# A change to a kernel

A Trainium2 kernel in Tile. Each change is traced through the code before it is run; then its result is given, and at the end why.

## The inputs

From the reference program:

~~~python
D_MODEL = 1024
BATCH = 1
SEQ = 1024
DEPTH = 1
N_MEM = 256
EPS = 1e-6
SSD_D_INNER = D_MODEL
SSD_HEAD_DIM = 64
SSD_HEADS = SSD_D_INNER // SSD_HEAD_DIM
SSD_GROUPS = 4
SSD_HEADS_PER_GROUP = SSD_HEADS // SSD_GROUPS
SSD_STATE = 128
SSD_CONV = 4
SSD_CHUNK = 128
SSD_CONV_DIM = SSD_D_INNER + 2 * SSD_GROUPS * SSD_STATE
DIL_PAIRS = ((128, 1), (512, 4), (2048, 16))
DIL_HEADS_PER_GROUP = 4
DIL_HEAD_DIM = 64
DIL_HEADS = len(DIL_PAIRS) * DIL_HEADS_PER_GROUP
DIL_WIDTH = DIL_HEADS * DIL_HEAD_DIM
DIL_OUT_WIDTH = DIL_HEADS_PER_GROUP * DIL_HEAD_DIM
MEM_HEADS = 4
MEM_HEAD_DIM = 192
MEM_WIDTH = MEM_HEADS * MEM_HEAD_DIM
ROPE_THETA = 500000.0
ROPE_FRACTION = 4
PEER_HEADS = 8
PEER_N_KEYS = 128
PEER_EXPERTS = PEER_N_KEYS * PEER_N_KEYS
PEER_QUERY_DIM = 256
PEER_TOPK = 16
PEER_BLOCK = 64
N_BRANCHES = 3
OFF_Z = 0
OFF_XBC = OFF_Z + SSD_D_INNER
OFF_DT = OFF_XBC + SSD_CONV_DIM
OFF_DQ = OFF_DT + SSD_HEADS
OFF_DK = OFF_DQ + DIL_WIDTH
F32 = jnp.float32
~~~

The reference program's inputs, by name, type and shape:

~~~text
x: float32 [1, 1024, 1024]
mem: float32 [1, 256, 1024]
positions: int32 [1, 1024]
norm_mix_w: float32 [1, 1024]
w_in: float32 [1, 1024, 9232]
ssd_conv_w: float32 [1, 4, 2048]
ssd_conv_b: float32 [1, 2048]
ssd_dt_bias: float32 [1, 16]
ssd_a_log: float32 [1, 16]
ssd_d: float32 [1, 16]
ssd_norm_w: float32 [1, 1024]
dil_q_norm_w: float32 [1, 64]
dil_k_norm_w: float32 [1, 64]
mem_norm_w: float32 [1, 1024]
w_mem_kv: float32 [1, 1024, 1536]
mem_q_norm_w: float32 [1, 192]
mem_k_norm_w: float32 [1, 192]
w_ssd_br: float32 [1, 1024, 1024]
w_dil_br: float32 [1, 256, 1024]
w_mem_br: float32 [1, 768, 1024]
w_out: float32 [1, 1024, 1024]
norm_ffn_w: float32 [1, 1024]
peer_w_query: float32 [1, 1024, 2048]
peer_sub_keys: float32 [1, 8, 2, 128, 128]
peer_down: float32 [1, 16384, 1024]
peer_up: float32 [1, 16384, 1024]
~~~

## The kernel

This version passes the check below. Parts that the changes do not touch are left out, as marked.

~~~python
import math
from contextlib import ExitStack
import numpy as np
import concourse.bass as bass
import concourse.tile as tile
from concourse import mybir
from concourse._compat import with_exitstack
F32 = mybir.dt.float32
F32R = mybir.dt.float32r
I32 = mybir.dt.int32
U32 = mybir.dt.uint32
AF = mybir.ActivationFunctionType
ALU = mybir.AluOpType
AX = mybir.AxisListType
P = 128
D = 1024
S = 1024
HB = 512
NT = 4
NMEM = 256
EPS = 1e-6
OFF_Z = 0
OFF_XBC = 1024
OFF_DT = 3072
OFF_DQ = 3088
OFF_DK = OFF_DQ + 768
OFF_DV = OFF_DK + 768
OFF_MQ = OFF_DV + 768
OFF_GATE = OFF_MQ + 768
TOPK = 16
PAIRS = [(a, min(TOPK, TOPK // (a + 1))) for a in range(TOPK)]
NCAND = sum(n for _, n in PAIRS)
NEG = -1e30
SLAB = 528
C_ID, C_LE, C_GT, C_MCUR, C_MPREV, C_M3C, C_M3P, C_Q2 = 0, 128, 256, 384, 512, 640, 768, 896
C_SEL, C_INV = 1408, 1432
N_CST = 1440
K_ID, K_IOTA, N_KEEP = 0, 128, 256
V_MIX, V_FFN, V_MEM, V_SSD, V_CW, V_CB, V_D = 0, 8, 16, 24, 32, 96, 112
N_VEC = 120
R_DTB, R_ALOG, R_DQ, R_DK, R_MQ, R_MK = 0, 16, 32, 96, 160, 352
N_ROW = 544
# ... lines 43 to 50 left out
    c[:, C_MPREV:C_MPREV + P] = np.where(col >= row, 0.0, NEG)
    same = (row % 4) == (col % 4)
    c[:, C_M3C:C_M3C + P] = np.where(same & (col // 4 <= row // 4), 0.0, NEG)
    c[:, C_M3P:C_M3P + P] = np.where(same, 0.0, NEG)
    for r in range(4):
        for p in range(P):
            c[p, C_Q2 + r * P + 4 * (p % 32) + r] = 1.0
    for k in range(6):
        for p in range(P):
            c[p, C_SEL + k * 4 + (k * P + p) // 192] = 1.0
    c[:, C_INV:C_INV + 8] = np.exp(np.float32(-math.log(500000.0) * (2.0 / 16)) * np.arange(8, dtype=np.float32))
    keep = np.zeros((P, N_KEEP), np.float32)
    keep[:, K_ID:K_ID + P] = row == col
    keep[:, K_IOTA:K_IOTA + P] = col
    return c, keep
NA = 2
GATHERED = [t for t in range(8) if t % 4 < (4 - NA if t < 4 else NA)]
DENSE = [t for t in range(8) if t not in GATHERED]
ND = len(DENSE)
HEADS_A = [0, 1], [2, 3]
HEADS_B = [6, 7], [4, 5]
LAG = 6
AHEAD = 32
KEPT = 14
NSL = 21
URGENT = 300
EVAC = 300
G1, G2, G3, H1, H3, L1, L2, L3, WG = 2.2, 2.2, 2.2, 3.0, 2.0, 4.5, 4.5, 2.0, 6.0
POOLDOT = 300
ND_ROWS, NU_ROWS, PIN = 3, 3, 1
LOW = 0
NWR = 4
NWH = 3
NWORK = 14
GROUP = 4
WT = 16
@with_exitstack
def tile_hybrid_block(ctx: ExitStack, tc: tile.TileContext, keep_d, cst_d, vec_d, row_d, pos_d, xT_d, memT_d, w_in, w_mem_kv,
                      w_ssd_br, w_dil_br, w_mem_br, w_out, w_query, subk_d, down_d, up_d, downT_d, out, taps=None):
    nc = tc.nc
    count = [0]
    pe_us = [0.0]
    def pool(name, stack=ctx, space=None, side="left"):
        kw = {"space": space} if space else {}
        if space != bass.MemoryType.DRAM:
            kw.update(side=side, reuse_waits="tile")
        return stack.enter_context(tc.tile_pool(name=name, bufs=1, **kw))
    fixed = pool("fixed")
    gsmall = pool("gsmall")
    upool = pool("upool")
    wpool = pool("wpool")
    small = pool("small")
    rows4 = pool("rows4")
    dram = pool("dram", space=bass.MemoryType.DRAM)
    front_stack = ctx.enter_context(ExitStack())
    early_stack = front_stack.enter_context(ExitStack())
    ffix = pool("ffix", front_stack, side="right")
    fsmall = pool("fsmall", front_stack, side="right")
    slabs = pool("slabs", front_stack, side="right")
    psum = pool("psum", early_stack, space=bass.MemoryType.PSUM)
    psums = {"mm": (psum, 4), "s": (psum, 4)}
    def new(pl, shape, dt, tag, bufs):
        count[0] += 1
        return pl.tile(shape, dt, tag=tag, name=f"{tag}_{count[0]}", bufs=bufs)
    def slab(dt=F32, width=512):
        return new(slabs, [P, SLAB], dt, "slab", NSL)[:, :width]
    def work(dt=F32, width=512):
        return new(slabs, [P, SLAB], dt, "work", NWORK)[:, :width]
    def uslab(dt=F32, width=512):
        return new(upool, [P, 512], dt, "uslab", 16)[:, :width]
    def tiny(n, dt=F32, tag="tiny", bufs=12):
        return new(small, [P, 64], dt, tag, bufs)[:, :n]
    def tiny2(n, dt=F32, tag="tiny2", bufs=6):
        return new(fsmall if tag in ("tiny2", "dt") else small, [P, 128 if tag == "tiny2" else n], dt, tag, bufs)[:, :n]
    def gtiny(n, dt, tag, bufs):
        return new(gsmall, [P, n], dt, tag, bufs)[:, :n]
    def bank(tag):
        pl, bufs = psums[tag]
        return new(pl, [P, 512], F32, tag, bufs)
    def big_ps():
        return bank("mm")
    def ps():
        return bank("s")
    def cost(ap, rate):
        n = 1
        for x in ap.shape[1:]:
            n *= x
        pe_us[0] += rate * max(n, 64) / 2400.0
    def mm(o, lhsT, rhs, **kw):
        cost(o, 4 if rhs.dtype == F32 else 1)
        nc.tensor.matmul(o, lhsT, rhs, **kw)
    def tr(o, x, i):
        cost(o, 2)
        nc.tensor.transpose(o, x, i)
    def tap(name, index, ap):
        if taps and name in taps:
            nc.sync.dma_start(taps[name][index], ap)
    keep = fixed.tile([P, N_KEEP], F32, name="keep")
    nc.sync.dma_start(keep, keep_d)
    vec = fixed.tile([P, N_VEC], F32, name="vec")
# ... lines 151 to 153 left out
    cst = ffix.tile([P, N_CST], F32, name="cst")
    nc.sync.dma_start(cst, cst_d)
    row = ffix.tile([P, N_ROW], F32, name="row")
    nc.sync.dma_start(row, row_d.partition_broadcast(P))
    pos_i = ffix.tile([P, 8], I32, name="pos_i")
# ... lines 159 to 161 left out
    ones = ffix.tile([P, P], F32, name="ones")
    nc.gpsimd.memset(ones, 1.0)
    last_w = [None]
    def after_weights():
        return tc.issue_after(last_w[0].ins) if last_w[0] is not None else ExitStack()
    def par(*jobs):
        alive = {i: 0.0 for i in range(len(jobs))}
        got = [None] * len(jobs)
        while alive:
            i = min(alive, key=alive.get)
# ... lines 172 to 179 left out
    def some(gen, n):
        for _ in range(n):
            if next(gen, "end") == "end":
                return
            yield
    def chain(*gens):
        got = []
        for g in gens:
            got.append((yield from g))
        return got
    def rsqrt(src, n, mul, add):
        x = tiny(n)
        nc.vector.tensor_scalar(out=x, in0=src, scalar1=mul, scalar2=add, op0=ALU.mult, op1=ALU.add)
        i = tiny(n, I32)
        nc.vector.tensor_scalar(out=i, in0=x.bitcast(I32), scalar1=1, scalar2=None, op0=ALU.logical_shift_right)
        y = tiny(n)
        nc.vector.tensor_scalar(out=y.bitcast(I32), in0=i, scalar1=-1.0, scalar2=float(0x5F3759DF), op0=ALU.mult, op1=ALU.add)
        t = tiny(n)
        for _ in range(3):
            nc.vector.scalar_tensor_tensor(t, y, -0.5, y, op0=ALU.mult, op1=ALU.mult)
            nc.vector.tensor_tensor(out=t, in0=t, in1=x, op=ALU.mult)
            nc.vector.scalar_tensor_tensor(y, t, 1.5, y, op0=ALU.add, op1=ALU.mult)
        return y
    def split(src, hi, lo):
        nc.scalar.copy(hi, src)
        nc.vector.tensor_tensor(out=lo, in0=src, in1=hi.bitcast(F32), op=ALU.subtract)
    def rms_bcast(chunks, ntile, inv_n, eps):
        w = ntile * P
        wide = ps()
        for k, c in enumerate(chunks):
            s = work(width=w)
            nc.scalar.activation(out=s, in_=c, func=AF.Square)
            mm(wide[0:1, 0:w], ones[:, 0:1], s, start=k == 0, stop=k == len(chunks) - 1)
        s = work(width=w)[0:1, :]
        nc.scalar.copy(s, wide[0:1, 0:w])
        ss = ps()
        for i in range(ntile):
            tr(ss[:, i:i + 1], s[:, i * P:(i + 1) * P], ident[0:1, 0:1])
        r = rsqrt(ss[:, 0:ntile], ntile, inv_n, eps)
        b = ps()
        for i in range(ntile):
            mm(b[:, i * P:(i + 1) * P], r[:, i:i + 1].to_broadcast([P, P]), ident, start=True, stop=True)
        return b[:, 0:w]
    def weight_block(w, cols, k0, nk):
        width = sum(n for _, n in cols)
        def block(dt, tag, bufs):
            return new(wpool, [P, 512], dt, tag, bufs)[:, 0:nk * width].rearrange("p (k c) -> p k c", k=nk)
        raw = block(F32, "wraw", NWR)
        at = 0
        for c0, n in cols:
            last_w[0] = nc.sync.dma_start(raw[:, :, at:at + n],
                                          w[k0 * P:(k0 + nk) * P, c0:c0 + n].rearrange("(k p) c -> p k c", p=P))
            at += n
        hi, lo = block(F32R, "whi", NWH), block(F32R, "wlo", NWH)
        with tc.high_priority(offset=URGENT):
            split(raw, hi, lo)
        return hi, lo
    def mm_feat(w, cols, nk, act, evac, before_last=None):
        starts = [c0 + at for c0, n in cols for at in range(0, n, P)]
        wide = 4 if psums["mm"][1] == 4 else 2
        for c0 in range(0, len(starts), wide):
            group = starts[c0:c0 + wide]
            now = []
            for x in group:
                if now and now[-1][0] + now[-1][1] == x:
                    now[-1] = (now[-1][0], now[-1][1] + P)
                else:
                    now.append((x, P))
            step = 4 // len(group)
            acc = [big_ps() for _ in group]
            for k0 in range(0, nk, step):
                hi, lo = weight_block(w, now, k0, step)
                for c in range(len(group)):
                    for k in range(step):
                        ah, al = act[k0 + k]
                        first, last = k0 + k == 0, k0 + k == nk - 1
                        h, l = hi[:, k, c * P:(c + 1) * P], lo[:, k, c * P:(c + 1) * P]
                        mm(acc[c], h, ah, start=first, stop=False)
                        mm(acc[c], h, al, start=False, stop=False)
                        mm(acc[c], l, ah, start=False, stop=last)
                yield
                if before_last and k0 + 2 * step == nk:
                    before_last()
            for c in range(len(group)):
                with tc.high_priority(offset=EVAC):
                    evac(c0 + c, acc[c])
    def mm_tok(w, cols, nk, act, pick, ntile, evac):
# ... lines 267 to 269 left out
        for k0 in range(0, nk, step):
            hi, lo = weight_block(w, cols, k0, step)
            for i in range(ntile):
                for k in range(step):
                    ah, al = pick(act[k0 + k][0], i), pick(act[k0 + k][1], i)
                    first, last = k0 + k == 0, k0 + k == nk - 1
                    o = acc[i // per][:, i % per, :]
                    mm(o, ah, hi[:, k, :], start=first and i % per == 0, stop=False, skip_group_check=True)
                    mm(o, ah, lo[:, k, :], start=False, stop=False, skip_group_check=True)
                    mm(o, al, hi[:, k, :], start=False, stop=last, skip_group_check=True)
            yield
        for n in range(ntile // per):
            with tc.high_priority(offset=EVAC):
                evac(n, acc[n])
    def natural(ap, i):
        return ap[:, i * P:(i + 1) * P]
    def by4(ap, i):
        return ap[:, i:HB:4]
    picks = [natural, by4, by4]
    cos16 = ffix.tile([P, 8, 16], F32, name="cos16")
    sin16 = ffix.tile([P, 8, 16], F32, name="sin16")
# ... lines 291 to 293 left out
    a3 = ang.rearrange("p (t f) -> p t f", f=8)
    nc.vector.tensor_copy(a3, cst[:, C_INV:C_INV + 8].unsqueeze(1).to_broadcast([P, 8, 8]))
    nc.vector.tensor_tensor(out=a3, in0=a3, in1=pos_f.unsqueeze(2).to_broadcast([P, 8, 8]), op=ALU.mult)
    turns = tiny(64)
    nc.vector.tensor_scalar(out=turns, in0=ang, scalar1=1.0 / (2 * math.pi), scalar2=12582912.0, op0=ALU.mult, op1=ALU.add)
    nc.vector.tensor_scalar(out=turns, in0=turns, scalar1=12582912.0, scalar2=None, op0=ALU.subtract)
    c1 = 6.28125
    c2 = 0.00193500518798828125
# ... lines 302 to 307 left out
    PI = 3.1415925
    for src, dst, at in ((quarter, cos16, 0), (ang, sin16, 8)):
        nc.vector.tensor_scalar(out=src, in0=src, scalar1=PI, scalar2=-PI, op0=ALU.min, op1=ALU.max)
        nc.scalar.activation(out=dst[:, :, at:at + 8], in_=src.rearrange("p (t f) -> p t f", f=8), func=AF.Sin)
    nc.vector.tensor_copy(cos16[:, :, 8:16], cos16[:, :, 0:8])
    nc.vector.tensor_scalar(out=sin16[:, :, 0:8], in0=sin16[:, :, 8:16], scalar1=-1.0, scalar2=None, op0=ALU.mult)
    cw = ffix.tile([P, 80], F32, name="cw")
    nc.vector.tensor_scalar(out=cw, in0=vec[:, V_CW:V_CW + 80], scalar1=0.5, scalar2=None, op0=ALU.mult)
    a_neg = ffix.tile([P, 16], F32, name="a_neg")
    nc.scalar.activation(out=a_neg, in_=row[:, R_ALOG:R_ALOG + 16], func=AF.Exp)
    nc.vector.tensor_scalar(out=a_neg, in0=a_neg, scalar1=-1.0, scalar2=None, op0=ALU.mult)
    mqk = ffix.tile([P, 192], F32, name="mqk")
    nc.vector.tensor_tensor(out=mqk, in0=row[:, R_MQ:R_MQ + 192], in1=row[:, R_MK:R_MK + 192], op=ALU.mult)
    halo = ffix.tile([P, 16, 3], F32, name="halo")
    state = ffix.tile([P, 4, 256], F32, name="state")
    nc.gpsimd.memset(halo, 0.0)
    nc.gpsimd.memset(state, 0.0)
    def norm_u(src_d, t0, width, vcol):
        xs = []
        for k in range(8):
            x = slab(width=width)
            with after_weights():
                nc.sync.dma_start(x, src_d[k * P:(k + 1) * P, t0:t0 + width])
            xs.append(x)
        b = rms_bcast(xs, width // P, 1.0 / D, EPS)
        for k in range(8):
            nc.vector.scalar_tensor_tensor(xs[k], xs[k], vec[:, vcol + k:vcol + k + 1], b, op0=ALU.mult, op1=ALU.mult)
        return xs
    def split_u(xs):
        u = []
        for x in xs:
            hi, lo = uslab(F32R), uslab(F32R)
            split(x, hi, lo)
            u.append((hi, lo))
        return u
    y_park = dram.tile([2, 16, P, HB], F32, name="y_park")
    Y_AT = [0, 8, 10]
    Y_N = [8, 2, 6]
    W_BR = [w_ssd_br, w_dil_br, w_mem_br]
    def park_y(hf, b, k, y):
        nc.sync.dma_start(y_park[hf, Y_AT[b] + k], y)
    def gated(hf, u, q, b, merged):
        gate = [None] * 4
        def take_gate(c, p):
            gate[c] = slab()
            nc.scalar.activation(out=gate[c], in_=p, func=AF.Tanh, scale=0.5)
        def take_branch(c, p):
            if merged[4 * q + c] is None:
                merged[4 * q + c] = gate[c]
                nc.vector.scalar_tensor_tensor(gate[c], gate[c], 1.0, p, op0=ALU.add, op1=ALU.mult)
            else:
                nc.vector.scalar_tensor_tensor(gate[c], gate[c], 1.0, p, op0=ALU.add, op1=ALU.mult)
                m = merged[4 * q + c]
                nc.gpsimd.tensor_tensor(out=m, in0=m, in1=gate[c], op=ALU.add)
# ... lines 362 to 365 left out
        def __init__(self, n, chunk, loads=True):
            self.n, self.chunk, self.loads = n, chunk, loads
            self.raw, self.done = {}, {}
        def fetch(self, k):
            if k < self.n and k not in self.raw:
                self.raw[k] = slab()
                with after_weights():
                    nc.sync.dma_start(self.raw[k], self.chunk(k))
        def prepare(self, k=0):
            if k < self.n and k not in self.done:
                if self.loads:
                    self.fetch(k)
                hi, lo = slab(F32R), slab(F32R)
                split(self.raw[k] if self.loads else self.chunk(k), hi, lo)
                self.done[k] = hi, lo
                if self.loads:
                    self.fetch(k + 1)
                    self.fetch(k + 2)
        def __getitem__(self, k):
            self.prepare(k)
            self.prepare(k + 1)
            return self.done[k]
    def ssd_dt(hf, u):
        raw = new(wpool, [P, 128], F32, "wdt", 1)
# ... lines 390 to 462 left out
        def take_z(c, pst):
            sz[c] = slab()
            nc.scalar.activation(out=sz[c], in_=pst, func=AF.Tanh, scale=0.5)
            nc.vector.scalar_tensor_tensor(sz[c], sz[c], 1.0, pst, op0=ALU.add, op1=ALU.mult)
        yield from mm_feat(w_in, [(OFF_Z + 256 * g, 256)], 8, u, take_z)
        return xbc, sz
    def ssd_scan(hf, g, dts, proj):
# ... lines 470 to 472 left out
        for c in range(NT):
# ... lines 474 to 481 left out
            nc.vector.tensor_tensor(out=xd[:, 0:256].rearrange("p (h d) -> p h d", h=4), in0=tp[:, 0:256].rearrange("p (h d) -> p h d", h=4),
                                    in1=dt[:, hs].unsqueeze(2).to_broadcast([P, 4, 64]), op=ALU.mult)
            nc.vector.tensor_tensor(out=xd[:, 256:512].rearrange("p (h d) -> p h d", h=4), in0=xd[:, 0:256].rearrange("p (h d) -> p h d", h=4),
                                    in1=dec[:, hs].unsqueeze(2).to_broadcast([P, 4, 64]), op=ALU.mult)
            btok = new(fsmall, [P, 256], F32, "btok", 2)
            nc.scalar.copy(btok[:, 0:128], tp[:, 256:384])
            G = work()
            G3 = G.rearrange("p (h s) -> p h s", h=4)
            nc.gpsimd.tensor_tensor(out=G3, in0=le.unsqueeze(1).to_broadcast([P, 4, P]),
                                    in1=da[:, hs].unsqueeze(2).to_broadcast([P, 4, P]), op=ALU.mult)
            sg = ps()
            mm(sg, gt, G, start=True, stop=True)
            L = work()
            nc.scalar.activation(out=L, in_=sg, func=AF.Exp)
            nc.vector.tensor_tensor(out=btok[:, 128:256], in0=tp[:, 384:512], in1=le, op=ALU.mult)
            L3 = L.rearrange("p (h s) -> p h s", h=4)
            nc.vector.tensor_tensor(out=L3, in0=L3, in1=btok[:, 128:256].unsqueeze(1).to_broadcast([P, 4, P]), op=ALU.mult)
            yp = ps()
            mm(yp[:, 256:512], cT[:, cols], state[:, g, :], start=True, stop=True, skip_group_check=True)
            for h in range(4):
                mm(yp[:, h * 64:(h + 1) * 64], L3[:, h, :], xd[:, h * 64:(h + 1) * 64], start=True, stop=True, skip_group_check=True)
            yt = G[:, 0:256]
            nc.vector.tensor_tensor(out=yt.rearrange("p (h d) -> p h d", h=4), in0=yp[:, 256:512].rearrange("p (h d) -> p h d", h=4),
                                    in1=dec[:, 128 + c * 16 + 4 * g:128 + c * 16 + 4 * g + 4].unsqueeze(2).to_broadcast([P, 4, 64]), op=ALU.mult)
            nc.vector.tensor_tensor(out=yt, in0=yt, in1=yp[:, 0:256], op=ALU.add)
            sp = ps()
# ... lines 508 to 511 left out
            tot = dec[:, 64 + c * 16 + 4 * g:64 + c * 16 + 4 * g + 4]
            nc.gpsimd.tensor_tensor(out=st3, in0=st3, in1=tot.unsqueeze(2).to_broadcast([P, 4, 64]), op=ALU.mult)
            nc.vector.tensor_tensor(out=state[:, g, :], in0=state[:, g, :], in1=sp[:, 0:256], op=ALU.add)
            for q in range(2):
# ... lines 516 to 521 left out
        for q in range(2):
            nc.vector.scalar_tensor_tensor(y[q], y[q], vec[:, V_SSD + 2 * g + q:V_SSD + 2 * g + q + 1], b, op0=ALU.mult, op1=ALU.mult)
            tap("yssd", (slice((2 * g + q) * P, (2 * g + q + 1) * P), slice(hf * HB, hf * HB + HB)), y[q])
            park_y(hf, 0, 2 * g + q, y[q])
    kv = {}
    kv_park = dram.tile([3, P, 4, 512], F32, name="kv_park")
    def dil_project(hf, u, g):
        qk = [None] * NT
        ss = tiny(32)
        def take_qk(i, pst):
            qk[i] = slab()
            nc.scalar.copy(qk[i], pst[:, 0, :])
            sq = slab()
            nc.scalar.activation(out=sq, in_=pst[:, 0, :], func=AF.Square)
            nc.vector.tensor_reduce(out=ss[:, i * 8:(i + 1) * 8], in_=sq.rearrange("p (h d) -> p h d", d=64), axis=AX.X, op=ALU.add)
        yield from mm_tok(w_in, [(OFF_DQ + 256 * g, 256), (OFF_DK + 256 * g, 256)], 8, u, natural, NT, take_qk)
        r = rsqrt(ss, 32, 1.0 / 64, EPS)
        for i in range(NT):
            q3 = qk[i].rearrange("p (h d) -> p h d", d=64)
            nc.vector.tensor_tensor(out=q3, in0=q3, in1=r[:, i * 8:(i + 1) * 8].unsqueeze(2).to_broadcast([P, 8, 64]), op=ALU.mult)
            for j, rr in ((0, R_DQ), (1, R_DK)):
                nc.gpsimd.tensor_tensor(out=q3[:, 4 * j:4 * j + 4, :], in0=q3[:, 4 * j:4 * j + 4, :],
                                        in1=row[:, rr:rr + 64].unsqueeze(1).to_broadcast([P, 4, 64]), op=ALU.mult)
            a = tiny2(128).rearrange("p (h d) -> p h d", d=16)
            b = tiny2(128).rearrange("p (h d) -> p h d", d=16)
            tt = hf * NT + i
            nc.gpsimd.tensor_tensor(out=b[:, :, 0:8], in0=q3[:, :, 8:16], in1=sin16[:, tt, 0:8].unsqueeze(1).to_broadcast([P, 8, 8]), op=ALU.mult)
            nc.gpsimd.tensor_tensor(out=b[:, :, 8:16], in0=q3[:, :, 0:8], in1=sin16[:, tt, 8:16].unsqueeze(1).to_broadcast([P, 8, 8]), op=ALU.mult)
            nc.vector.tensor_tensor(out=a, in0=q3[:, :, 0:16], in1=cos16[:, tt, :].unsqueeze(1).to_broadcast([P, 8, 16]), op=ALU.mult)
            nc.vector.tensor_tensor(out=q3[:, :, 0:16], in0=a, in1=b, op=ALU.add)
        vs = [slab(), slab()]
        def take_v(n, pst):
            nc.scalar.copy(vs[n], pst)
        yield from mm_tok(w_in, [(OFF_DV + 256 * g, 256)], 8, u, picks[g], NT, take_v)
        qkT = []
        for ch in range(4):
            tp = ps()
            for i in range(NT):
                tr(tp[:, i * P:(i + 1) * P], qk[i][:, ch * P:(ch + 1) * P], ident)
            dst = slab()
            nc.scalar.copy(dst, tp)
            qkT.append(dst)
            yield
        for i in range(NT):
            kv[hf, g, i] = ([picks[g](k, i) for k in qkT[2:4]], vs[i // 2][:, (i % 2) * 256:(i % 2) * 256 + 256])
        if hf == 0:
            if g:
                for n, t in enumerate(qkT[2:4] + vs):
                    nc.sync.dma_start(kv_park[g, :, n, :], t)
            else:
                for n in range(2):
                    nc.sync.dma_start(kv_park[0, :, 0, n * P:(n + 1) * P], kv[0, 0, NT - 1][0][n])
                nc.sync.dma_start(kv_park[0, :, 0, 256:512], kv[0, 0, NT - 1][1])
        return qkT[0:2]
    def kv_load(g):
        ts = []
        for n in range(4 if g else 1):
            t = slab()
            with after_weights():
                nc.sync.dma_start(t, kv_park[g, :, n, :])
            ts.append(t)
        if g == 0:
            kv[0, 0, "last"] = ([ts[0][:, 0:128], ts[0][:, 128:256]], ts[0][:, 256:512])
        else:
            for i in range(NT):
                kv[0, g, i] = ([picks[g](k, i) for k in ts[0:2]], ts[2 + i // 2][:, (i % 2) * 256:(i % 2) * 256 + 256])
    def unit(hf, g, i, qT, st):
        blocks = [kv[hf, g, i]]
        if g == 0:
            if i > 0:
                blocks.append(kv[hf, g, i - 1])
            elif hf > 0:
                blocks.append(kv[0, 0, "last"])
        elif hf > 0:
            blocks.append(kv[hf - 1, g, i])
        nb = len(blocks)
        nk = nb * P
        mask = cst[:, (C_M3C if g == 2 else C_MCUR):][:, 0:nk]
        pr = [work(), work()]
        nm = tiny(4)
        for hp in range(2):
            sp = ps()
            rows = slice(64 * hp, 64 * hp + 64)
            for hh in range(2):
                for n, (kT, _) in enumerate(blocks):
                    mm(sp[:, hh * 256 + n * P:hh * 256 + (n + 1) * P], picks[g](qT[hh], i)[rows], kT[hh][rows], start=True, stop=True)
            for hh in range(2):
                h = 2 * hh + hp
# ... lines 610 to 638 left out
        for s, o, eng in ((a, 0, nc.vector), (b, 4, nc.gpsimd)):
# ... lines 640 to 646 left out
    def states():
        two = [work(width=528), work(width=528)]
        return [two[i // 2][:, (i % 2) * 264:(i % 2) * 264 + 264] for i in range(NT)]
    def dil_units(hf, g, qT, other):
        if hf:
            kv_load(g)
        st = states()
        for i in range(NT):
            unit(hf, g, i, qT, st[i])
            if other:
                join(other[i], st[i])
            yield
        return other or st
    def dil_order(st1):
        nat = states()
        for n in range(NT):
            pp = ps()
            for r in range(4):
                mm(pp[:, 0:264], cst[32 * n:32 * n + 32, C_Q2 + r * P:C_Q2 + (r + 1) * P], st1[r][32 * n:32 * n + 32, :],
                   start=r == 0, stop=r == 3, tile_position=(32 * n, 0))
            nc.scalar.copy(nat[n], pp[:, 0:264])
        return nat
# ... lines 669 to 689 left out
    mem_park = dram.tile([2, 3, P, 512], F32, name="mem_park")
# ... lines 691 to 700 left out
            def take_v(i, pst):
                nc.scalar.copy(s[1][:, 256:512] if i == 0 else s[2][:, 0:256], pst[:, 0, 0:256])
                nc.scalar.copy(s[2][:, 256 + i * P:256 + (i + 1) * P], pst[:, 0, 256:384])
            def take_k(i, pst):
                nc.scalar.copy(mk[i][:, 0:384], pst[:, 0, :])
# ... lines 706 to 725 left out
    PIECES = [[(0, 0, 128, 0), (1, 0, 64, 128)], [(2, 0, 128, 256), (1, 64, 64, 192)]]
# ... lines 727 to 737 left out
        def take(c, pst):
            qm[c] = slab()
            nc.scalar.copy(qm[c], pst)
            sq = slab()
            nc.scalar.activation(out=sq, in_=qm[c], func=AF.Square)
            at = C_SEL + 4 * (3 * j + c) + 2 * j
            mm(wide[0:2, :], cst[:, at:at + 2], sq, start=c == 0, stop=c == 2)
# ... lines 745 to 801 left out
    h_park = dram.tile([S, D], F32, name="h_park")
    hn_park = dram.tile([S, D], F32, name="hn_park")
    hnT_park = dram.tile([8, P, NA * P], F32, name="hnT_park")
# ... lines 805 to 808 left out
            def take(c, pst):
                k = 4 * q + c
                h[k] = slab()
                with after_weights():
                    nc.sync.dma_start(h[k], xT_d[k * P:(k + 1) * P, t0:t0 + HB])
                nc.vector.scalar_tensor_tensor(h[k], pst, 0.5, h[k], op0=ALU.mult, op1=ALU.add)
                tap("h", (slice(k * P, (k + 1) * P), slice(t0, t0 + HB)), h[k])
            yield from mm_feat(w_out, [(q * 512, 512)], 8, Splitter(8, lambda k: merged[k], False), take)
        def park(chunks, dst, tiles):
            for i in tiles:
                for q in range(2):
                    tp = ps()
                    for c in range(4):
                        tr(tp[:, c * P:(c + 1) * P], chunks[4 * q + c][:, i * P:(i + 1) * P], ident)
                    s = work()
                    nc.scalar.copy(s, tp)
                    nc.sync.dma_start(dst[t0 + i * P:t0 + (i + 1) * P, q * 512:(q + 1) * 512], s)
                yield
        b = rms_bcast(h, NT, 1.0 / D, EPS)
        hn = []
# ... lines 829 to 839 left out
        yield from park(hs, hn_park, [i for i in range(NT) if hf * NT + i in GATHERED])
        yield from park(h, h_park, range(NT))
        return hn
    def top16(x, v, ix):
        nc.vector.max(out=v[:, 0:8], in_=x)
        nc.vector.max_index(out=ix[:, 0:8], in_max=v[:, 0:8], in_values=x)
        nc.vector.match_replace(out=x, in_to_replace=v[:, 0:8], in_values=x, imm_value=-3e38)
        nc.vector.max(out=v[:, 8:16], in_=x)
        nc.vector.max_index(out=ix[:, 8:16], in_max=v[:, 8:16], in_values=x)
# ... lines 849 to 886 left out
    sc_park = dram.tile([8, 4, P, 512], F32, name="sc_park")
    scored = set()
    def route(hf, hn, aside):
        def project(qd):
            qT = [None] * 4
            def take(c, pst):
                qT[c] = slab()
                nc.scalar.copy(qT[c], pst)
            sk = slab()
            with after_weights():
                nc.sync.dma_start(sk, subk_d[:, qd * 512:(qd + 1) * 512])
            yield from mm_feat(w_query, [(qd * 512, 512)], 8, hn, take)
            return qT, sk
        def scores(qd, got):
            qT, sk = got
            for i in range(NT):
                sp = ps()
                for c in range(4):
                    mm(sp[:, c * P:(c + 1) * P], qT[c][:, i * P:(i + 1) * P], sk[:, c * P:(c + 1) * P], start=True, stop=True)
                sc = slab()
                nc.scalar.copy(sc, sp)
                nc.sync.dma_start(sc_park[hf * NT + i, qd], sc)
                scored.add((hf * NT + i, qd))
                yield
        got = yield from project(0)
        for qd in range(4):
            if qd == 1:
                aside()
            if qd < 3:
                _, got = yield from par((scores(qd, got), NT), (project(qd + 1), 8))
            else:
                yield from scores(qd, got)
    def heads(first, later):
        found = {}
        for tt, qd in [(t, q) for q in range(4) for t in first] + [(t, q) for t in later for q in range(4)]:
            while (tt, qd) not in scored:
                yield IDLE
            if qd == 0:
# ... lines 925 to 927 left out
            for _ in two_heads(qd, sc, *found[tt]):
                yield paces["heads" if tt in first else "later"]
            if qd == 3:
                expert, gate = found[tt][0], softmax_of(tt, *found[tt])
                if tt in GATHERED:
                    queue.append((tt, *slots_for_gather(expert, gate)))
                else:
                    routed[tt] = expert, gate
    def softmax_of(tt, expert, top):
        t3 = top.rearrange("p (h k) -> p h k", h=8)
        gate = gtiny(P, F32, "gate", 4)
        g3 = gate.rearrange("p (h k) -> p h k", h=8)
        nc.vector.tensor_tensor(out=g3, in0=t3, in1=t3[:, :, 0:1].to_broadcast([P, 8, 16]), op=ALU.subtract)
        nc.scalar.activation(out=gate, in_=gate, func=AF.Exp)
        s = tiny(8)
        nc.vector.tensor_reduce(out=s, in_=g3, axis=AX.X, op=ALU.add)
        nc.vector.reciprocal(s, s)
        nc.vector.tensor_tensor(out=g3, in0=g3, in1=s.unsqueeze(2).to_broadcast([P, 8, 16]), op=ALU.mult)
        tap("expert", (slice(tt * P, (tt + 1) * P),), expert)
        tap("gate", (slice(tt * P, (tt + 1) * P),), gate)
        return gate
    def slots_for_gather(expert, gate):
        ids = gtiny(2 * P, I32, "ids", 3)
        nc.vector.tensor_copy(ids[:, 0:128], expert)
        tp = ps()
        tr(tp[:, 0:128], expert, ident)
        nc.vector.tensor_copy(ids[:, 128:256], tp[:, 0:128])
        return ids, gate
    zpad = [rows4.tile([P, 4, 4, 32], F32, name=f"zpad{i}") for i in range(2)]
    for z in zpad:
        nc.gpsimd.memset(z, 0.0)
    def row4(tag, bufs):
        return new(rows4, [P, D], F32, tag, bufs)
    def pinned(ins):
        if PIN:
            tc.keep_in_program_order(ins)
    def dots(tt, ids, gate):
        tok = slice(tt * P, (tt + 1) * P)
        hn = row4("rowd", ND_ROWS + 1)
        nc.sync.dma_start(hn, hn_park[tok, :])
        act = gtiny(P, F32, "act", 2)
        late = []
        def dot(j, r):
            for i, x in late:
                pinned(nc.scalar.activation(out=x, in_=x, func=AF.Copy, accum_out=act[:, i:i + 1]))
            late.clear()
            if tt < NT and j % POOLDOT == POOLDOT - 1:
                pinned(nc.gpsimd.tensor_tensor(out=r, in0=r, in1=hn, op=ALU.mult))
                late.append((j, r))
            else:
                pinned(nc.vector.tensor_tensor_reduce(out=r, in0=r, in1=hn, scale=1.0, scalar=0.0, op0=ALU.mult, op1=ALU.add,
                                                      accum_out=act[:, j:j + 1]))
        rows = []
        for j in range(128):
            r = row4("rowd", ND_ROWS + 1)
            nc.gpsimd.indirect_dma_start(out=r, out_offset=None, in_=down_d,
                                         in_offset=bass.IndirectOffsetOnAxis(ap=ids[:, j:j + 1], axis=0))
            rows.append((j, r))
            if len(rows) == ND_ROWS:
                dot(*rows.pop(0))
            yield
        for x in rows:
            dot(*x)
        for i, x in late:
            nc.scalar.activation(out=x, in_=x, func=AF.Copy, accum_out=act[:, i:i + 1])
        coef = gtiny(P, F32, "coef", 2)
        nc.scalar.activation(out=coef, in_=act, func=AF.Gelu)
        nc.vector.tensor_tensor(out=coef, in0=coef, in1=gate, op=ALU.mult)
        tap("coef", (tok,), coef)
        tp = ps()
        tr(tp[:, 0:128], coef, ident)
        cT = gtiny(P, F32, "coefT", 2)
        nc.vector.tensor_copy(cT, tp[:, 0:128])
        ready.append((tt, ids, cT))
    def ups(tt, ids, cT):
        tok = slice(tt * P, (tt + 1) * P)
        c3 = cT.rearrange("p (q j) -> p q j", q=4)
        up = new(up_pool[0], [P, D], F32, "up", 1)
        rows = []
        def diagonal(q, s):
            at = 32 * q + 4 * s
            return zpad[s % 2].rearrange("p j q c -> p (j q c)")[:, at:at + 3 * 129 + 1:129]
        def add(s, jj, q, r):
            if jj == 0 and q == 0:
                for p in range(4):
                    nc.gpsimd.memset(diagonal(p, (s - 2) % 8), 0.0)
                for p in range(4):
                    nc.vector.tensor_copy(diagonal(p, s), c3[:, p, 4 * s:4 * s + 4])
            for hh in range(2):
                x = nc.tensor.matmul(up[32 * q:32 * q + 32, hh * 512:(hh + 1) * 512], zpad[s % 2][:, jj, q, :], r[:, hh * 512:(hh + 1) * 512],
                                     start=s == 0 and jj == 0, stop=s == 7 and jj == 3, tile_position=(0, 32 * q), skip_group_check=True)
                if hh == 0:
                    pinned(x)
            pe_us[0] += 0.41
        for s in range(8):
            for jj in range(4):
                for q in range(4):
                    t = 32 * q + 4 * s + jj
                    r = row4("rowu", NU_ROWS)
                    nc.gpsimd.indirect_dma_start(out=r, out_offset=None, in_=up_d,
                                                 in_offset=bass.IndirectOffsetOnAxis(ap=ids[:, 128 + t:129 + t], axis=0))
                    rows.append((s, jj, q, r))
                    if len(rows) == NU_ROWS:
                        add(*rows.pop(0))
                    yield
        for x in rows:
            add(*x)
        h = row4("rowu", NU_ROWS)
        nc.sync.dma_start(h, h_park[tok, :])
        nc.vector.tensor_tensor(out=h, in0=h, in1=up, op=ALU.add)
        nc.sync.dma_start(out[tok, :], h)
    NB = ND * P // WT
    w_park = dram.tile([NB, P, P, WT], F32, name="w_park")
    def gates_of(d, expert, gate, alloc, ps, hot, stage_of):
        t, slots = alloc(), alloc()
        ei = gtiny(P, I32, "ei", 1)
        nc.vector.tensor_copy(ei, expert)
        nc.vector.tensor_scalar(out=ei, in0=ei, scalar1=7, scalar2=None, op0=ALU.logical_shift_right)
        nc.vector.tensor_copy(t[:, 0:128], ei)
        nc.vector.scalar_tensor_tensor(t[:, 128:256], t[:, 0:128], -128.0, expert, op0=ALU.mult, op1=ALU.add)
        nc.scalar.copy(t[:, 256:384].bitcast(F32R), gate)
        nc.vector.tensor_tensor(out=t[:, 384:512], in0=gate, in1=t[:, 256:384], op=ALU.subtract)
        tp = ps()
        for n in range(4):
            tr(tp[:, n * P:(n + 1) * P], t[:, n * P:(n + 1) * P], ident)
        nc.scalar.copy(slots, tp)
        yield
        sl = slots.rearrange("p (n t) -> p n t", n=4)
        iota4 = iota.unsqueeze(1).to_broadcast([P, 4, P])
        for b in range(P // WT):
            stage = stage_of(b)
            for t4 in range(WT // 4):
                t0 = b * WT + t4 * 4
                def of(n):
                    return sl[:, n, t0:t0 + 4].unsqueeze(2).to_broadcast([P, 4, P])
                o2, oh, ol = (hot(n).rearrange("p (t c) -> p t c", t=4) for n in range(3))
                nc.vector.tensor_tensor(out=o2, in0=iota4, in1=of(1), op=ALU.is_equal)
                nc.vector.tensor_tensor(out=oh, in0=iota4, in1=of(0), op=ALU.is_equal)
                nc.gpsimd.tensor_tensor(out=ol, in0=oh.bitcast(F32), in1=of(3), op=ALU.mult)
                for tq in range(4):
                    nc.scalar.activation(out=oh[:, tq, :], in_=oh[:, tq, :].bitcast(F32), func=AF.Copy, scale=sl[:, 2, t0 + tq:t0 + tq + 1])
# ... lines 1069 to 1078 left out
    def dense(hn, dpool):
        NW = ND * P
        def dslab(dt=F32):
            return new(dpool, [P, NW], dt, "coef", 16)
        acc = []
        for n, tt in enumerate(DENSE):
# ... lines 1085 to 1088 left out
        for k in range(8):
            x = dslab()[:, 0:NA * P]
            with after_weights():
                nc.sync.dma_start(x, hnT_park[k])
            split(x, hn[k][0][:, 0:NA * P], hn[k][1][:, 0:NA * P])
        def hidden(c):
            p = ps()[:, 0:NW]
            for k0 in (0, 4):
                raw = new(wpool, [P, 512], F32, "wraw", NWR)
                last_w[0] = nc.sync.dma_start(raw.rearrange("p (k e) -> p k e", k=4), downT_d[c][:, k0:k0 + 4, :])
                hi, lo = new(wpool, [P, 512], F32R, "whi", NWH), new(wpool, [P, 512], F32R, "wlo", NWH)
                split(raw, hi, lo)
                for k in range(4):
                    ah, al = hn[k0 + k]
                    h, l = natural(hi, k), natural(lo, k)
                    mm(p, h, ah, start=k0 + k == 0, stop=False)
                    mm(p, h, al, start=False, stop=False)
                    mm(p, l, ah, start=False, stop=k0 + k == 7)
            g = dslab() if LAG < c < KEPT else new(dpool, [P, NW], F32, "g", LAG + 1)
            nc.scalar.activation(out=g, in_=p, func=AF.Gelu)
            if KEPT <= c < AHEAD:
                nc.sync.dma_start(g_park[c], g)
            return g
        def parked(c):
            g = new(dpool, [P, NW], F32, "g", LAG + 1)
            nc.sync.dma_start(g, g_park[c])
            return g
        ahead = {}
        g_park = dram.tile([P, P, NW], F32, name="g_park")
        def begin():
            for c in [*range(LAG + 1, AHEAD), *range(LAG + 1)]:
                g = hidden(c)
                if c < KEPT:
                    ahead[c] = g
                yield
        def gates():
# ... lines 1125 to 1127 left out
            def hot(n):
                step[0] += n == 0
                return hots[:, 3 * (step[0] % 2) + n, :]
            for d, tt in enumerate(DENSE):
                if tt >= NT:
                    while tt not in routed:
                        next(sides[-1][0])
                        yield
                    yield from gates_of(d, *routed[tt], dslab, big_ps, hot, lambda b: [(0, P, stages[:, b % 2])])
        paces.update(gather=G3, heads=H3, later=L3)
        yield from par((gates(), 66), (begin(), AHEAD))
        wbig = [None]
        def product(c):
            g = ahead.pop(c)
            if c % 8 == 0:
                wbig[0] = new(dpool, [P, NB, 8, WT], F32, "wbig", 2)
                last_w[0] = nc.sync.dma_start(wbig[0], w_park[:, :, c:c + 8, :].rearrange("b p c t -> p b c t"))
            g3 = g.rearrange("p (b t) -> p b t", t=WT)
            nc.vector.tensor_tensor(out=g3, in0=g3, in1=wbig[0][:, :, c % 8, :], op=ALU.mult)
            hi, lo = dslab(F32R), dslab(F32R)
            split(g, hi, lo)
            return hi, lo
        for c0 in range(0, P, GROUP):
            coef = [None] * GROUP
            for dh in range(2):
                o = [big_ps() for _ in range(ND)]
                for j in range(GROUP):
                    c = c0 + j
                    if dh == 0:
                        if KEPT <= c + LAG < P:
                            ahead[c + LAG] = (parked if c + LAG < AHEAD else hidden)(c + LAG)
                        coef[j] = product(c)
                    raw = new(wpool, [P, 512], F32, "wraw", NWR)
                    last_w[0] = nc.sync.dma_start(raw, up_d[c * P:(c + 1) * P, dh * 512:(dh + 1) * 512])
                    hi = new(wpool, [P, 512], F32R, "whi", NWH)
                    lo = new(wpool, [P, 512], F32R, "wlo", NWH)
                    split(raw, hi, lo)
                    ch, cl = coef[j]
                    for n in range(ND):
                        mm(o[n], natural(ch, n), hi, start=j == 0, stop=False)
                        mm(o[n], natural(ch, n), lo, start=False, stop=False)
                        mm(o[n], natural(cl, n), hi, start=False, stop=j == GROUP - 1)
                    yield
                for n in range(ND):
                    a = acc[n][:, dh * 512:(dh + 1) * 512]
                    nc.vector.tensor_tensor(out=a, in0=a, in1=o[n], op=ALU.add)
        for n, tt in enumerate(DENSE):
            nc.sync.dma_start(out[tt * P:(tt + 1) * P, :], acc[n])
    def ssd(hf, u, last):
        dts, proj = yield from chain(ssd_dt(hf, u), ssd_proj(hf, u, 0))
        for g in range(4):
            beside = (ssd_proj(hf, u, g + 1), 12) if g < 3 else last
            _, proj = yield from par((ssd_scan(hf, g, dts, proj), 4), beside)
        return proj
    def attend(hf, u, mp):
        _, mp = yield from par((mem_units(hf, 0, mp), 6), (mem_proj(hf, u, 1), 8))
        _, q1 = yield from par((mem_units(hf, 1, mp), 6), (dil_project(hf, u, 1), 16))
        st, q2 = yield from par((dil_units(hf, 1, q1, None), 4), (dil_project(hf, u, 2), 16))
        _, q0 = yield from par((dil_units(hf, 2, q2, st), 4), (dil_project(hf, u, 0), 16))
        return q0, dil_order(st)
    def front(hf, u, before):
        merged = [None] * 8
        mp = (yield from ssd(hf, u, (chain(*before, mem_proj(hf, u, 0)), 8 + 34 * len(before))))[-1]
        q0, nat = yield from attend(hf, u, mp)
        yield from par((dil_close(hf, q0, nat), 4), (gated(hf, u, 0, 0, merged), 16))
        if hf:
            early.append(early_gates())
            paces.update(gather=G2, later=L2)
            sides.append([early[0], pe_us[0]])
        for q, b in ((0, 2), (0, 1), (1, 0), (1, 2), (1, 1)):
            yield from gated(hf, u, q, b, merged)
        kv.clear()
        return merged
    queue, ready, routed = [], [], {}
    paces = {}
    IDLE = 1.0
    sides = []
    def early_gates():
        def stage_of(b):
            return [(32 * k, 32, work().rearrange("p (c t) -> p c t", t=WT)) for k in range(4)]
        for d, tt in enumerate(DENSE):
            if tt < NT:
                while tt not in routed:
                    yield IDLE
                for _ in gates_of(d, *routed[tt], work, ps, lambda n: work(F32R), stage_of):
                    yield paces["gates"]
    def gathers():
        works = [(queue, dots, []), (ready, ups, [])]
        while True:
            idle = True
            for todo, job, now in works:
                if not now and todo and (job is dots or up_pool):
                    now.append(job(*todo.pop(0)))
                if now:
                    idle = False
                    if next(now[0], "end") == "end":
                        now.pop()
                    yield paces["gather"]
            if idle:
                yield IDLE
    def main():
        u = split_u(norm_u(xT_d, 0, HB, V_MIX))
        merged = yield from front(0, u, [mem_prepare()])
        del u
        hn = yield from close(0, merged)
        xs = []
        paces.update(gather=G1, heads=H1, later=L1, gates=WG)
        sides.append([heads(*HEADS_A), pe_us[0]])
        yield from route(0, hn, lambda: xs.extend(norm_u(xT_d, HB, HB, V_MIX)))
        del hn
        sides.append([gathers(), pe_us[0]])
        u = split_u(xs)
        early_stack.close()
        later = pool("later_ps", front_stack, space=bass.MemoryType.PSUM)
        psums.update(mm=(later, 4), s=(later, 2))
        up_pool.append(pool("up_pool", space=bass.MemoryType.PSUM, side="right"))
        merged = yield from front(1, u, [])
        del u, xs
        hn = yield from close(1, merged)
        while len(routed) < NA:
            next(sides[0][0])
        for _ in early[0]:
            pass
        sides.append([heads(*HEADS_B), pe_us[0]])
        yield from route(1, hn, lambda: None)
        front_stack.close()
        last = pool("last_ps", space=bass.MemoryType.PSUM)
        psums.update(mm=(last, 4), s=(last, 2))
        yield from dense(hn, pool("dpool", side="right"))
    up_pool, early = [], []
    for _ in main():
# ... lines 1259 to 1267 left out
    while busy:
        busy = any([next(side[0], IDLE) != IDLE for side in sides]) or queue or ready
def _layout(inp):
    def f(a):
        return np.ascontiguousarray(a)
    def per(v, n):
        return np.asarray(v).reshape(n, P).T
    cst, keep = shape_constants()
    vec = np.concatenate(
        [per(inp["norm_mix_w"][0], 8), per(inp["norm_ffn_w"][0], 8), per(inp["mem_norm_w"][0], 8), per(inp["ssd_norm_w"][0], 8),
         np.asarray(inp["ssd_conv_w"][0]).reshape(4, 16, P).transpose(2, 1, 0).reshape(P, 64), per(inp["ssd_conv_b"][0], 16),
         per(np.repeat(np.asarray(inp["ssd_d"][0]), 64), 8)], axis=1)
    rows = np.concatenate([np.asarray(inp[n][0]) for n in
                           ("ssd_dt_bias", "ssd_a_log", "dil_q_norm_w", "dil_k_norm_w", "mem_q_norm_w", "mem_k_norm_w")])
    down = np.asarray(inp["peer_down"][0])
# ... lines 1283 to 1291 left out
def kernel(**inputs):
# ... lines 1293 to 1296 left out
    for name, a in _layout(inputs).items():
        arrays[f"in_{name}_dram"] = a
        args.append(nc.dram_tensor(f"in_{name}_dram", a.shape, mybir.dt.from_np(a.dtype), kind="ExternalInput").ap())
    args.append(nc.dram_tensor("out_0_dram", (S, D), F32, kind="ExternalOutput").ap())
# ... lines 1301 to 1305 left out
~~~

## The check

Each version is built for the chip and then run in the instruction-level simulator with its race detector on. The run must end, and the outputs must be finite and agree with the reference within bounds. A version can fail by a data race, a semaphore race, a deadlock, NaN or inf, wrong values, a read of memory that it has not written, or a refusal by the build. The simulator fills memory that was never written with NaN and refuses most reads of bytes that still belong to an earlier tile. Tile gives a tile its slot at its first write; tiles of one tag take their slots in the order in which the code first writes them, while other ready work may be reordered; a deadlock over slots is found when the kernel is built.

## Change 1, to the kernel above

~~~diff
--- before.py
+++ after.py
@@ -69,15 +69,15 @@
 ND = len(DENSE)
 HEADS_A = [0, 1], [2, 3]
 HEADS_B = [6, 7], [4, 5]
-LAG = 6
+LAG = 4
 AHEAD = 32
 KEPT = 14
-NSL = 21
+NSL = 19
 URGENT = 300
 EVAC = 300
 G1, G2, G3, H1, H3, L1, L2, L3, WG = 2.2, 2.2, 2.2, 3.0, 2.0, 4.5, 4.5, 2.0, 6.0
 POOLDOT = 300
-ND_ROWS, NU_ROWS, PIN = 3, 3, 1
+ND_ROWS, NU_ROWS, PIN = 4, 3, 1
 LOW = 0
 NWR = 4
 NWH = 3
~~~

### Trace

1. The diff has one hunk with three edits.
 - `LAG` 6→4. It sets the depth of tag `g` (`LAG + 1`, 7→5), the test `LAG < c < KEPT` in `hidden`, both ranges in `begin`, and the prefetch index `c + LAG` in `dense`.
 - `NSL` 21→19. It sets the slots of tag `slab` in pool `slabs` (`[P, 528]` F32, right side).
 - `ND_ROWS` 3→4. It sets the depth of the `rows` list in `dots` and the slots of `rowd` (`ND_ROWS + 1`, 4→5, each `[P, 1024]` F32).

2. `ND_ROWS`. The `hn` row takes one `rowd` slot for the whole job. In the loop, j=0, 1, 2 fill three rows. At j=3 `len(rows) == ND_ROWS`, so `dot(*rows.pop(0))` follows, leaving three. At j=4 a fourth row is gathered and row 1 is dotted. Live at the peak: `hn` + 4 = 5, which equals the new slot count. At j=127 three rows remain and `for x in rows: dot(*x)` drains them. `POOLDOT` is 300, so `j % 300 == 299` never holds for j < 128 and `late` stays empty. Closed.

3. Space. `rowd` grows by 1024·4 = 4096 bytes per partition. `slab` shrinks by 2·528·4 = 4224 bytes while the front pools live. After `front_stack.close()`, `dpool` has two `g` tiles fewer: NW = ND·P, and `GATHERED` is t = 0, 1, 4, 5, so `DENSE` is 2, 3, 6, 7, ND = 4, NW = 512, 2048 bytes each, 4096 bytes saved. Neither phase grows. Closed.

4. `NSL` = 19. `norm_u` holds 8 slabs; `close` holds `merged`, `h` and Splitter pairs. Its body, `gated` and several `slab()` users are only partly printed, so the peak cannot be formed. This stays open; an overflow there would show as a slot deadlock.

5. `LAG` and the keys of `ahead`. `begin` walks `[*range(5, 32), *range(5)]` and keeps c < 14, so the keys are 0..13. c = 14..31 go to `g_park`. The product loop fills `ahead[c + 4]` when `KEPT <= c + LAG`, first at c = 10 with key 14, through `parked`. At c = 28 the key is 32, through `hidden`. At c = 123 it is 127, and beyond that the test `< P` stops. Every `ahead.pop(c)` has its key. Tag `g` at c = 10 and later holds c..c+4, at most 5 tiles in 5 slots. Closed for `g`.

6. Which slots do the kept tiles use? `g = dslab() if LAG < c < KEPT else new(dpool, ..., "g", LAG + 1)`. Now c = 5..13 satisfy the test: nine tiles go to tag `coef`, which still has `16` slots. With LAG 6 they were c = 7..13, seven tiles. c = 0..4 use the five `g` slots.

7. Does the first product group still fit in `coef`? At c0 = 0, dh = 0, each j runs `coef[j] = product(c)`, and `product` does `hi, lo = dslab(F32R), dslab(F32R)`. Four products take 8 slots. None may be released in dh = 0, because dh = 1 reads `ch, cl = coef[j]` again. Kept tiles 5..13 are read next only by `product(5)` onward, in groups c0 = 4, 8 and 12. Need: 9 + 8 = 17 against 16. The former count was 7 + 8 = 15, which fits, so the count agrees with the passing code.

8. Could a slot come free earlier? After nine kept tiles, seven remain: `hi`, `lo` of products 0, 1, 2 and `hi` of product 3. The `lo` of product 3, written by the subtract in `split`, is the 17th.
 - Freeing a kept tile needs `product(5)`, whose own `hi` and `lo` are later first writes of the same tag.
 - Freeing `hi` of product 0 needs the dh = 1 matmuls. Those write `o = [big_ps() for _ in range(ND)]`, four banks from `mm`, which has four: `psums.update(mm=(last, 4), ...)`. The dh = 0 banks are released only after the add into `acc`, which follows the j = 3 matmuls, and `mm(o[n], natural(cl, n), hi, ...)` reads the missing `lo`.
 Both ways return to the waiting write. The four `g` tiles 0..3 are in another tag and cannot help. The unprinted part of `gates` and the `acc` setup can only add users of `coef`, never remove these.

9. Could reordering avoid it? Tiles of one tag are first written in code order, and all nine kept tiles are written in `begin`, before the product loop. No schedule has fewer than 17 live, so the cycle stands on every schedule.

10. Ranking. The `coef` cycle is certain and is found when the kernel is built. The unproven `slab` pressure of step 4 would fail the same way. The forecast is a deadlock over slots of tag `coef` at the first group of `dense`.

Verdict before the run: it deadlocks (chance of passing: 3 in 100).

### Result

The version deadlocked.

~~~text
DeadlockException: Deadlock detected!
Tile coef_5058_24602 (needed by I-24604, InstTensorTensor from kernel.py::205) is waiting for a slot of tag 'coef' of pool 'dpool' (bufs=16); all of that tag's slots are held by coef_4463_20661, coef_4480_20741, coef_4494_20834, coef_4511_20918, coef_4525_21006, coef_4542_21091, coef_4558_21189, coef_4573_21268, coef_4590_21366, coef_5039_24516, coef_5040_24517, coef_5045_24544, coef_5046_24545, coef_5051_24573, coef_5052_24574, coef_5057_24601.
Tile g_5200_25270 (needed by I-25271, InstDMACopy from kernel.py::1114) is waiting for a slot of tag 'g' of pool 'dpool' (bufs=5); all of that tag's slots are held by g_4984_23973, g_4997_24078, g_5153_25049, g_5160_25080, g_5193_25239.
Tile rowu_5071_24660 (needed by I-24663, InstDMACopy from kernel.py::1027) is waiting for a slot of tag 'rowu' of pool 'rows4' (bufs=3); all of that tag's slots are held by rowu_5033_24502, rowu_5050_24566, rowu_5062_24623.
Tile whi_5077_24691 (needed by I-24693, InstTensorCopy from kernel.py::204) is waiting for a slot of tag 'whi' of pool 'wpool' (bufs=3); all of that tag's slots are held by whi_5060_24607, whi_5069_24644, whi_5073_24668.
Tile mm_5064_24638 (needed by I-24648, InstMatmult from kernel.py::141) is waiting for a slot of tag 'mm' of pool 'last_ps' (bufs=4); all of that tag's slots are held by mm_5034_24509, mm_5035_24510, mm_5036_24511, mm_5037_24512.
Tile wraw_5104_24817 (needed by I-24818, InstDMACopy from kernel.py::1161) is waiting for a slot of tag 'wraw' of pool 'wpool' (bufs=4); all of that tag's slots are held by wraw_5076_24689, wraw_5081_24718, wraw_5091_24755, wraw_5097_24783.
Tile rowd_5094_24773 (needed by I-24776, InstDMACopy from kernel.py::983) is waiting for a slot of tag 'rowd' of pool 'rows4' (bufs=5); all of that tag's slots are held by rowd_4846_23052, rowd_5056_24595, rowd_5063_24629, rowd_5075_24684, rowd_5080_24713.
[cut]
~~~

## Trying a fix

Steps 6 to 8 found it: `coef_5058`, wanted by the subtract at line 205, is the lo of product 3. The 16 holders are nine kept tiles, `coef_4463` to `coef_4590`, and seven product tiles. `LAG = 4` set it off; `KEPT = 12` restores seven kept tiles without adding SBUF.

~~~diff
--- before.py
+++ after.py
@@ -72,5 +72,5 @@
 LAG = 4
 AHEAD = 32
-KEPT = 14
+KEPT = 12
 NSL = 19
 URGENT = 300
~~~

Tiles 5..11 now stay in `coef`: 7 + 8 = 15 of 16 slots. Tiles 12..31 are parked, and the loop loads key 12 at c = 8, so every pop has its key. Tag `g` holds at most c..c+4, five of five. No pool grows. The risks are a shortage of `slab` tiles, though reaching `dense` likely clears it, and a second fault in `rowd` behind the first; neither has much weight. Chance of passing: 88 in 100.

The patched version passed the check.

The run confirms that fifteen of `coef`'s 16 slots suffice and that `NSL = 19`, `LAG = 4` and `ND_ROWS = 4` pass together; none was tested alone, and the patched version was not run on a chip. The patch cures the fault for the check and keeps the whole change. It gives up two kept tiles: c = 12 and 13 now go out to `g_park` and are loaded back.

## Why change 1 failed

The rule, from the message: the build stops when a tile's first write needs a slot that no holder can release. `LAG` sets the depth of tag `g`, but through `LAG < c < KEPT` in `hidden` it also decides how many tiles go to tag `coef`, whose 16 slots are a fixed number. Before the change `LAG = 6` kept c = 7..13 there, so 7 + 8 = 15 slots served the first group.

On a chip. The build stops while the instructions are being ordered, so no program exists and nothing reaches a chip.

The trace in hindsight. Steps 6 to 8 decided it, and the message bears out their count.

Step 5 is false in "Tag `g` at c = 10 and later holds c..c+4". Tiles 10..13 sit in `coef`, so at c = 10 only key 14 of those is in `g`. The range is right from c = 14. The limit of five stands.

Step 8's remark on the unprinted part of `gates` and the `acc` setup was not needed: the holder list shows that they kept no `coef` slot at that point.

Step 4's doubt over `NSL = 19` is settled in its favour for the check, since the patched version keeps that value and passes.

To carry over. When a constant both sizes one tag and decides which tiles go to another, recount the other tag: the tiles still kept there plus those that the loop must hold at once must fit its slots at every point, here first in the first group.
